# A change to a kernel

A Trainium2 kernel in raw Bass. Each change is traced through the code before it is run; then its result is given, and at the end why.

## The inputs

From the reference program:

~~~python
D_MODEL = 1024
BATCH = 1
SEQ = 512
DEPTH = 2
N_MIXERS = 2
N_POOL_LAYERS = (DEPTH + 1) // 2
N_ATTN_LAYERS = DEPTH // 2
POOL_WINDOWS = (2, 4, 8, 16)
N_POOL_GROUPS = len(POOL_WINDOWS)
POOL_GC = D_MODEL // N_POOL_GROUPS
HEAD_DIM = 64
N_HEADS = D_MODEL // HEAD_DIM
N_KV_HEADS = 4
N_GROUPS = N_HEADS // N_KV_HEADS
WINDOW = 128
BLOCK = 128
QKV_DIM = (N_HEADS + 2 * N_KV_HEADS) * HEAD_DIM
D_FF = 2816
CONV_W = 3
RMS_EPS = 1e-6
DEPTH_2 = 1
N_MIXERS_2 = 4
D_FF_2 = 4 * D_MODEL
CONV_KERNEL = 31
SHORT_CONV = 3
FOX_HEADS = 16
FOX_HEAD_DIM = D_MODEL // FOX_HEADS
Q_BLOCK = 128
GLA_HEADS = 4
GLA_DK = D_MODEL // 2
GLA_DV = D_MODEL
GLA_DK_HEAD = GLA_DK // GLA_HEADS
GLA_DV_HEAD = GLA_DV // GLA_HEADS
GLA_GATE_RANK = 16
GLA_TAU = 16.0
GLA_CHUNK = 64
_drawn_inputs = setup_inputs
def setup_inputs(seed=0):
    out = dict(first_inputs(seed))
    for name, value in second_inputs(seed + 1).items():
        if name != "x":
            out[name + "_2"] = value
    return out
def setup_inputs(seed=0):
    import zlib
    import numpy as np
    out = dict(_drawn_inputs(seed))
    spreads = {}
    factors = {'attn_b_qkv': 3.691,
     'attn_sinks': 3.156,
     'ffn_conv_b': 3.04,
     'a_b_in_2': 4.511,
     'a_ln_b_2': 5.132,
     'a_b_out_2': 3.093}
    for name, (base, spread) in spreads.items():
        noise = np.random.default_rng([zlib.crc32(name.encode()), seed]).standard_normal(out[name].shape)
        drawn = base * np.exp(spread * noise) if base else spread * noise
        out[name] = jnp.asarray(drawn.astype(out[name].dtype))
    for name, factor in factors.items():
        out[name] = (out[name] * factor).astype(out[name].dtype)
    return out
~~~

## The kernel

This version passes the check below. Parts that the changes do not touch are left out, as marked.

~~~python
from contextlib import ExitStack
import numpy as np
import concourse.bass as bass
from concourse import mybir
F32 = mybir.dt.float32
F32R = mybir.dt.float32r
ALU = mybir.AluOpType
ACT = mybir.ActivationFunctionType
AX_X = mybir.AxisListType.X
P = 128
D = 1024
T = 512
C = D // P
NBLK = T // P
EPS = 1e-6
WINDOWS = (2, 4, 8, 16)
PAD = max(WINDOWS)
HEADS, KV, HD = 16, 4, 64
REP = HEADS // KV
FF_PAIRS = 2816 // P
FF_PARTS = (8, 8, 6)
MLP_PARTS = (8, 8, 8, 8)
TAPS = 31
PE_TAPS = (10, 8, 8, 8, 8, 8, 14, 12)
SHIFTS = 2
GROUP = P // SHIFTS
GATE_AT = 5
DIAGS = 3
POOL_TAPS = (11, 11, 11, 11, 11, 11, 10, 5)
LATE_TAPS = (4, 5, 6, 6, 6, 6, 0, 0)
PARTS = 6
SLOTS = 4
AHEAD = 3
KT = 8
MASKED = -1.0e30
OVERLAY = 17584
MIX_STEPS = 16
VEC_PARTS = [("pool_b", C), ("pool_scale", C), ("g_mix0", C), ("g_mix1", C), ("g_ffn0", C), ("g_ffn1", C),
             ("g_final", C), ("g_mix2", C), ("g_mlp2", C), ("b_qkv", 12), ("b_in", 2 * C), ("conv_b", C),
             ("ln_g", C), ("ln_b", C), ("b_out", C), ("sinks", HEADS), ("glu", 2 * FF_PAIRS * 8),
             ("conv_w", C * TAPS)]
VEC = {}
_at = 0
for _name, _n in VEC_PARTS:
    VEC[_name] = _at
    _at += _n
VEC_COLS = _at
CST_DIST, CST_INV, CST_ID = 0, 2 * P, 2 * P + PAD
CST_COLS = CST_ID + P
SLOPE = [float(np.float32(2.0 ** (-8.0 / HEADS * (h + 1)))) for h in range(HEADS)]
QKV_ORDER = (8, 10, 0, 1, 2, 3, 9, 11, 4, 5, 6, 7)
FIRST_UNITS = 6
STEPS = [(pr, n, ih) for pr in range(2) for n in range(NBLK) for ih in range(2)]
QKV_SLOT_TILES, WO_SLOT_TILES = 7, 8
WO_SLOT = 7
WO_HALVES = [(kh, th, c) for kh in range(2) for th in range(2) for c in range(C)]
SPLIT_SLOT = {0: (9,), 1: (10,), 2: (11,), 4: (12,), 5: (13,), 6: (14,), 7: (15,), 12: (16,), 13: (17,), 14: (18,), 15: (19,)}
QKV_EVICT_SLOT = {1: 6, 3: 8}
QKV_EVICT_EARLY = {3: 7, 5: 9, 6: 10, 7: 11}
QKV_OUT_SLOT = {2: 6, 3: 7, 4: 8, 5: 9, 6: 10, 7: 11}
V1_SLOT = 4
HALF_SLOT = 16
class Phase:
    def __init__(self, name, weights, units, tiles, unit, chain):
        self.name, self.weights, self.units, self.tiles = name, weights, units, tiles
        self.unit, self.chain = unit, chain
        self.end_chain = chain + (2 * units if name == "pool" else units)
def plan(w):
    phases, unit, chain = {}, 0, 0
    def add(name, weights, units, tiles):
        nonlocal unit, chain
        phases[name] = ph = Phase(name, weights, units, tiles, unit, chain)
        unit, chain = unit + units, ph.end_chain
    def add_mlp(kind, parts, per_part):
        order = [("up", 0)]
        for q in range(1, len(parts)):
            order += [("up", q), ("down", q - 1)]
        order.append(("down", len(parts) - 1))
        for what, q in order:
            if what == "up":
                add(f"{kind}_up{q}", w[f"{kind}_up{q}"], per_part * parts[q], C)
            else:
                add(f"{kind}_down{q}", w[f"{kind}_down{q}"], C, parts[q])
    add("pool", w["pool"], 4, 4)
    add_mlp("ffn0", FF_PARTS, 2)
    add("qkv", w["qkv"], 12, C)
    add("wo", w["wo"], C, C)
    add_mlp("ffn1", FF_PARTS, 2)
    add("ain", w["ain"], 2 * C, C)
    add("aout", w["aout"], C, C)
    add_mlp("mlp", MLP_PARTS, 1)
    return phases, unit, chain
def row(t, c):
    if isinstance(c, int):
        return t[:, c, :]
    return t[:, bass.ds(c, 1), :].rearrange("p o n -> p (o n)")
def col(t, e):
    return t[:, e:e + 1] if isinstance(e, int) else t[:, bass.ds(e, 1)]
def run(eng, step, n, peel_first=False, peel_last=False):
    lo, hi = int(peel_first), n - int(peel_last)
    if peel_first:
        step(0)
    if hi - lo == 1:
        step(lo)
    elif hi > lo:
        with eng.Fori(lo, hi) as i:
            step(i)
    if peel_last:
        step(n - 1)
def build(nc, xT, vec_in, cst_in, w_in, out):
    ph, UNITS, CHAINS = plan(w_in)
    order = list(ph.values())
    with ExitStack() as ctx:
        def sb(name, shape, dt=F32, scope=ctx):
            return scope.enter_context(nc.sbuf_tensor(name, shape, dt))
        def sem(name):
            return ctx.enter_context(nc.semaphore(name))
# ... lines 118 to 147 left out
        with ExitStack() as own:
            hv = sb("hv", [P, C, T], F32, own)
            hc = sb("hc", [P, 2, TAPS - 1 + T], F32, own)
            dg = sb("dg", [P, DIAGS, max(PE_TAPS) // SHIFTS, SHIFTS, GROUP], F32, own)
            tapped = sb("tapped", [P, PARTS, T], F32, own)
            shifted = sb("shifted", [P, 2, SHIFTS, max(PE_TAPS) - SHIFTS + T], F32, own)
        sb("overlay", [P, OVERLAY])
        res = sb("res", [P, C, T])
# ... lines 156 to 170 left out
        gate = sb("gate", [P, 2, T])
        prod = sb("prod", [P, 2, T])
        bank = [ctx.enter_context(nc.psum_tensor(f"bank{b}", [P, T], F32)) for b in range(8)]
        acc = bank[0:4]
        norm = bank[4:6]
        taps = bank[5]
        x_in = [sem(f"x_in{q}") for q in range(4)]
        head_loaded = sem("head_loaded")
# ... lines 179 to 195 left out
        near_steps = sem("near_steps")
        mix_steps = sem("mix_steps")
        mixed_act = sem("mixed_act")
        mixed_dve = sem("mixed_dve")
        mean_ready = sem("mean_ready")
        res_biased = sem("res_biased")
        pooled = sem("pooled")
        tap2_done = sem("tap2_done")
        tap1_done = sem("tap1_done")
        tap0_done = sem("tap0_done")
        gate_ready = sem("gate_ready")
        prod_ready = sem("prod_ready")
        act_hi = sem("act_hi")
        act_lo = sem("act_lo")
        qkv_ready = sem("qkv_ready")
        vT_done = sem("vT_done")
        v_ready = sem("v_ready")
        scores_done = sem("scores_done")
        wo_done = sem("wo_done")
        wo_free = sem("wo_free")
        q_scales = sem("q_scales")
        biased = sem("biased")
        max_steps = sem("max_steps")
        exp_done = sem("exp_done")
        den_steps = sem("den_steps")
        pT_done = sem("pT_done")
        pT_ready = sem("pT_ready")
        pv_done = sem("pv_done")
        p_scaled = sem("p_scaled")
        o_hi = sem("o_hi")
        o_lo = sem("o_lo")
        x2_ready = sem("x2_ready")
        sig_ready = sem("sig_ready")
        hc_ready = sem("hc_ready")
        hc_shifted = [sem(f"hc_shifted{b}") for b in range(2)]
        pairs_loaded = sem("pairs_loaded")
        diag_ready = sem("diag_ready")
        conv_done = sem("conv_done")
        tapped_ready = sem("tapped_ready")
        tapped_steps = sem("tapped_steps")
        tap_steps = sem("tap_steps")
        late_steps = sem("late_steps")
        hv_ready = sem("hv_ready")
        mean_done = sem("mean_done")
        xc_ready = sem("xc_ready")
        xcsq_ready = sem("xcsq_ready")
        early_pair = sem("early_pair")
        late_sums = sem("late_sums")
        sqsum_done = sem("sqsum_done")
        ln_scaled = sem("ln_scaled")
        ln_silu = sem("ln_silu")
        ln_hi = sem("ln_hi")
        ln_lo = sem("ln_lo")
        stored = sem("stored")
        ident = cst[:, CST_ID:CST_ID + P]
        def v(name, e=0):
            return col(vec, VEC[name] + e)
        qb, qs = pbs, q_scale
        dist = cst[:, CST_DIST:CST_DIST + 2 * P]
        def o_at(t, s):
            pr, n, ih = STEPS[s]
            return t[:, 4 * pr:4 * pr + 4, n * P:(n + 1) * P].rearrange("p (h i) q -> p h i q", h=2)[:, :, ih, :]
        def wo_unit_end(j):
            return WO_HALVES[j][1] == 1 and WO_HALVES[j][2] % 2 == 1
        def wo_ends(j):
            return sum(wo_unit_end(i) for i in range(j + 1))
        def wait_wo_evicted(eng, j):
            if wo_unit_end(j):
                eng.wait_ge(acc_free, ph["wo"].chain + wo_ends(j))
            else:
                eng.wait_ge(wo_free, j + 1 - wo_ends(j))
        def square_of(c):
            return sq[:, c] if c < 2 else tmp[:, c - 2] if c < 6 else gate[:, c - 6]
        on = slice(PAD, PAD + P + PAD)
        NORMS = ["pool", "ffn0", "qkv", "ffn1", "ain", "mlp"]
        GAIN = {"pool": "g_mix0", "ffn0": "g_ffn0", "qkv": "g_mix1", "ffn1": "g_ffn1", "mlp": "g_mlp2"}
        X = {"ffn0": 0, "qkv": C, "ffn1": 2 * C, "ain": 4 * C, "mlp": 5 * C}
        SS = {"ffn0": 1, "qkv": 10, "ffn1": 19, "ain": 36, "mlp": 36 + 17}
        SQ = {"ffn0": 0, "qkv": 8, "ffn1": 16, "ain": 32, "mlp": 48}
        ND = {"ffn0": 0, "qkv": 1, "ffn1": 2, "ain": 3, "mlp": 5}
        RR = {"pool": 0, "ffn0": 1, "qkv": 2, "ffn1": 3, "ain": 4, "mlp": 7}
        pair0, act0 = {}, {}
        pairs = acts = 0
        for name in ph:
            kind, _, part = name.rpartition("_up")
            if kind.startswith("ffn"):
                pair0[name], act0[name] = pairs, acts
                pairs, acts = pairs + FF_PARTS[int(part)], acts + FF_PARTS[int(part)]
            elif kind == "mlp":
                act0[name] = acts
                acts += MLP_PARTS[int(part)]
        def used(unit):
            return 2 * unit + 2 if isinstance(unit, int) and unit < 4 else unit + 5
        def loads(base, i, k):
            return 16 * (i + (base + k) // SLOTS + 1)
        block = ctx.enter_context(nc.Block())
        @block.sync
        def _(sp):
            def load(p, i, k):
                unit = p.unit + SLOTS * i + k
                if isinstance(unit, int) and unit < SLOTS:
                    free, at = None, unit - p.unit
                elif isinstance(i, int):
                    free, at = unit - SLOTS + 1, SLOTS * i + k
                else:
                    free, at = sp.snap(unit - SLOTS + 1), sp.snap(SLOTS * i + k)
                if free is None and k:
                    sp.wait_ge(x_in[k], 16)
                if p.name == "ain":
# ... lines 305 to 310 left out
            def load_qkv(p, e):
                sp.wait_ge(lo_done, p.unit + e - SLOTS + 1)
                sp.dma_start(raw[:, e % SLOTS, :], p.weights[QKV_ORDER[e]]).then_inc(w_loaded[e % SLOTS], 16)
            def load_wo(p, e):
                kh, c = e // SLOTS, 2 * (e % SLOTS)
                sp.wait_ge(lo_done, p.unit + e - SLOTS + 1)
                sp.dma_start(raw[:, e % SLOTS, :].rearrange("p (c n) -> p c n", c=2),
                             p.weights[c:c + 2, :, 4 * kh * P:4 * (kh + 1) * P].rearrange("c p n -> p c n"))\
                    .then_inc(w_loaded[e % SLOTS], 16)
            def load_pairs():
                w, i = VEC["conv_w"], CST_ID
                for s in range(SHIFTS):
                    rows = slice(s * GROUP, (s + 1) * GROUP)
                    sp.dma_start(pair_id[rows, :], cst_in[0:GROUP, i:i + GROUP]).then_inc(pairs_loaded, 16)
                    for g in range(SHIFTS):
                        n = C * TAPS - s
                        sp.dma_start(pair_w[rows, g, 0:n], vec_in[g * GROUP:(g + 1) * GROUP, w + s:w + s + n])\
                            .then_inc(pairs_loaded, 16)
            def shift_hc(c):
                n = PE_TAPS[c] - SHIFTS + T
                sp.wait_ge(hc_ready, c + 2)
                if c >= 2:
                    sp.wait_ge(conv_done, c - 1)
                for g in range(SHIFTS):
                    for s in range(SHIFTS):
                        sp.dma_start(shifted[s * GROUP:(s + 1) * GROUP, c % 2, g, 0:n],
                                     hc[g * GROUP:(g + 1) * GROUP, c % 2, s:s + n]).then_inc(hc_shifted[c % 2], 16)
            def load_conv_stage():
                ain, aout = ph["ain"], ph["aout"]
                shifts = {min(2 * c + KT - 1, 2 * C + SLOTS): c for c in range(C)}
                for n in range(ain.units + aout.units):
                    p, e = (ain, n) if n < ain.units else (aout, n - ain.units)
                    load(p, e // SLOTS, e % SLOTS)
                    if n in shifts:
                        shift_hc(shifts[n])
# ... lines 346 to 361 left out
        def _(pool):
# ... lines 363 to 365 left out
            for g in range(4):
                pool.wait_ge(near_steps, g + 2)
                nc.gpsimd.tensor_tensor(near[:, g + 1, on], near[:, g, on],
                                        near[:, g, PAD - (1 << g):2 * PAD + P - (1 << g)], ALU.add)\
                    .then_inc(near_steps, 1)
            def add_squares(name):
                per = 2 if name == "ain" else 1
                for n in range(per * C):
                    which, buf = (n % 2, n % 2) if name == "ain" else (0, n % 2)
                    pool.wait_ge(sq_ready, SQ[name] + n + 1)
                    pool.wait_ge(ssum_ready, SS[name] + n + 1)
                    nc.gpsimd.tensor_tensor(ssum[:, which, :], ssum[:, which, :], sq[:, buf, :], ALU.add)\
                        .then_inc(ssum_ready, 1)
            add_squares("ffn0")
# ... lines 380 to 394 left out
            for c in range(C):
                if c >= 2:
                    pool.wait_ge(hv_ready, c - 1)
                for k in range(1, POOL_TAPS[c]):
                    a = tapped[:, made % PARTS, :] if k == 1 else prod[:, c % 2, :]
# ... lines 400 to 406 left out
            pool.wait_ge(xcsq_ready, 4)
            nc.gpsimd.tensor_tensor(square_of(2), square_of(2), square_of(3), ALU.add).then_inc(early_pair, 1)
            add_squares("mlp")
        @block.tensor
        def _(pe):
            def three(out_, hi, lo, mh, ml, first, last):
                nc.tensor.matmul(out_, hi, mh, start=first, stop=False)
                nc.tensor.matmul(out_, hi, ml, start=False, stop=False)
                return nc.tensor.matmul(out_, lo, mh, start=False, stop=last)
            def chain(p, i, k, hi, lo):
                chain_no = p.chain + SLOTS * i + k
                pe.wait_ge(lo_done, p.unit + SLOTS * i + k + 1)
                pe.wait_ge(acc_free, chain_no - 3)
                for t in range(p.tiles):
                    w = slice(t * P, (t + 1) * P)
                    mm = three(acc[k][:], whi[:, k, w], wlo[:, k, w], hi[:, t, :], lo[:, t, :],
                               t == 0, t == p.tiles - 1)
                mm.then_inc(chain_done, 1)
# ... lines 425 to 440 left out
            def sum_features(name, which=0):
                adds = 17 if name in ("ain", "ffn1") else 9
                pe.wait_ge(ssum_ready, SS[name] + adds)
                if which == 0:
                    pe.wait_ge(rms_ready, RR[name])
                nc.tensor.matmul(norm[which][:], ones[:], ssum[:, which, :], start=True, stop=True)\
                    .then_inc(norm_done, 1)
            def project(name, first, peel_last=False):
                p = ph[name]
                def step(i):
                    peeled = first is not None and isinstance(i, int) and i == 0
                    n = 2 if peeled else 0
                    if peeled:
                        first_chains(name, first, n)
                    for k in range(n, SLOTS):
                        chain(p, i, k, xh, xl)
                run(pe, step, p.units // SLOTS - int(peel_last), peel_first=first is not None)
            def down(name, buf, acts_before):
                p = ph[name]
                pe.wait_ge(act_lo, acts_before + p.tiles)
                run(pe, lambda i: [chain(p, i, k, ahi[:, buf], alo[:, buf]) for k in range(SLOTS)],
                    C // SLOTS)
            def feed_forward(kind, parts):
                for q in range(len(parts)):
                    project(f"{kind}_up{q}", kind if q == 0 else None)
                    if q:
                        down(f"{kind}_down{q - 1}", (q - 1) % 2, act0[f"{kind}_up{q - 1}"])
                q = len(parts) - 1
                down(f"{kind}_down{q}", q % 2, act0[f"{kind}_up{q}"])
# ... lines 470 to 483 left out
            def token_sums(g):
                pe.wait_ge(pair_summed, g + 1)
                for b in range(NBLK):
                    mm = nc.tensor.matmul(norm[0][:, 0:NBLK], square_of(2 * g)[:, b * P:(b + 1) * P], pick[:, b, :],
                                          start=(g == 0 and b == 0), stop=(g == 3 and b == NBLK - 1))
                if g == 3:
                    mm.then_inc(sqsum_done, 1)
# ... lines 491 to 520 left out
            def keys(n):
                return P if n == 0 else 0
# ... lines 523 to 536 left out
            def transposes(s):
                n = STEPS[s][1]
                pe.wait_ge(p_scaled, s + 1)
                if s >= 1:
                    pe.wait_ge(pT_ready, s)
                for b in range(keys(n) // P, 2):
                    for j in range(REP):
                        mm = nc.tensor.transpose(bank[4 + b][:, j * P:(j + 1) * P],
                                                 prob[:, s % 3, j, b * P:(b + 1) * P], ident)
                mm.then_inc(pT_done, 1)
# ... lines 547 to 561 left out
            def value_transposes(pr):
                pe.wait_ge(qkv_ready, 8 if pr else 2)
                if pr:
                    pe.wait_ge(v_ready, 1)
                for n in range(NBLK):
                    mm = nc.tensor.transpose(bank[7][:, n * P:(n + 1) * P],
                                             qkvT[:, 10 + pr, n * P:(n + 1) * P], ident)
                mm.then_inc(vT_done, 1)
            def qkv_tile(x):
                u, t = FIRST_UNITS + x // C, x % C
                k, w = u % SLOTS, slice(t * P, (t + 1) * P)
                if t == 0:
                    pe.wait_ge(lo_done, p.unit + u + 1)
                    pe.wait_ge(acc_free, p.chain + u - 1)
                mm = three(acc[u % 2][:], whi[:, k, w], wlo[:, k, w], xh[:, t, :], xl[:, t, :], t == 0, t == C - 1)
                if t == C - 1:
                    mm.then_inc(chain_done, 1)
            def wo_tile(x):
# ... lines 580 to 586 left out
                if t == 0:
# ... lines 588 to 591 left out
                    elif last_pass and c in (2, 3):
                        pe.wait_ge(biased, REP * len(STEPS))
                    else:
                        wait_wo_evicted(pe, j - 4 if last_pass and c >= 4 else j - 2)
                mm = three(at[:, 0:2 * P], whi[:, k, w], wlo[:, k, w], ohi[:, 4 * kh + t, tok_],
                           olo[:, 4 * kh + t, tok_], t == 0, t == 3)
# ... lines 598 to 600 left out
            def dense(s):
                if s < WO_SLOT:
                    for _, x in zip(range(QKV_SLOT_TILES), qkv_left):
                        qkv_tile(x)
                else:
                    for _ in range(WO_SLOT_TILES):
                        wo_tile(next(wo_left))
# ... lines 608 to 628 left out
            for x in wo_left:
                wo_tile(x)
            wait_wo_evicted(pe, len(WO_HALVES) - 3)
            feed_forward("ffn1", FF_PARTS)
            p = ph["ain"]
            def convolve(c):
# ... lines 635 to 637 left out
                if c >= 2:
                    pe.wait_ge(hv_ready, c - 1)
                pairs = PE_TAPS[c] // SHIFTS
                for q in range(pairs):
# ... lines 642 to 646 left out
            def feature_sum(c):
                if c == 0:
                    pe.wait_ge(rms_ready, RR["ain"] + 2)
                pe.wait_ge(hv_ready, c + 1)
                mm = nc.tensor.matmul(norm[0][:], ones[:], hv[:, c, :], start=(c == 0), stop=(c == C - 1))
                if c == C - 1:
                    mm.then_inc(mean_done, 1)
# ... lines 654 to 684 left out
        def _(act):
            def split_hi(base, i, k, tiles=KT):
                if isinstance(i, int) and base + SLOTS * i + k >= UNITS:
                    return
                s, unit = k % SLOTS, base + SLOTS * i + k
                act.wait_ge(w_loaded[s], loads(base, i, k))
                if not (isinstance(unit, int) and unit < SLOTS):
                    act.wait_ge(chain_done, used(unit - SLOTS))
                nc.scalar.activation(whi[:, s, 0:tiles * P], raw[:, s, 0:tiles * P], ACT.Copy)\
                    .then_inc(hi_done, 1)
# ... lines 695 to 710 left out
            def root(name, which=0):
                act.wait_ge(norm_done, ND[name] + 1)
                nc.scalar.activation(rms[:], norm[which][:], ACT.Sqrt, scale=1.0 / D, bias=eps[:, 0:1])\
                    .then_inc(rms_ready, 1)
            def finish(name, norm_name, reads_done):
                p = ph[name]
                def step(i):
                    for k in range(SLOTS):
                        split_hi(p.unit, i, k + AHEAD)
                        act.wait_ge(acc_free, p.chain + SLOTS * i + k + 1)
                        prepare(norm_name, SLOTS * i + k, k % 2, reads_done)
                run(act, step, C // SLOTS)
            def plain(name, peel_last=False):
                p = ph[name]
                run(act, lambda i: [split_hi(p.unit, i, k + AHEAD) for k in range(SLOTS)], p.units // SLOTS,
                    peel_last=peel_last)
# ... lines 727 to 751 left out
            def mlp_up(name, buf, first, buffer_free):
                p, act_base = ph[name], act0[name]
                def step(i):
                    for k in range(SLOTS):
                        split_hi(p.unit, i, k + AHEAD)
                        if first and isinstance(i, int) and i == 0 and k == 0:
                            root(first)
                        act.wait_ge(prod_ready, act_base + SLOTS * i + k + 1)
                        act.wait_ge(chain_done, buffer_free)
                        nc.scalar.activation(row(ahi[:, buf], SLOTS * i + k), tmp[:, k, :], ACT.Copy)\
                            .then_inc(act_hi, 1)
                run(act, step, p.units // SLOTS, peel_first=bool(first))
            def feed_forward(kind, parts, layer, next_norm):
                n = len(parts)
                for q in range(n):
                    up = f"{kind}_up{q}"
                    free = ph[f"{kind}_down{q - 2}"].end_chain if q >= 2 else ph[up].chain
                    if kind == "mlp":
                        mlp_up(up, q % 2, kind if q == 0 else None, free)
                    else:
                        ffn_up(up, layer, q % 2, kind if q == 0 else None, free)
                    if q:
                        plain(f"{kind}_down{q - 1}")
                if next_norm:
                    finish(f"{kind}_down{n - 1}", next_norm, ph[f"{kind}_up{n - 1}"].end_chain)
                else:
                    plain(f"{kind}_down{n - 1}", peel_last=True)
# ... lines 779 to 789 left out
            def square(c):
                if c % 2 == 0:
                    act.wait_ge(x_in[c // 2], 16)
                nc.scalar.activation(square_of(c), res[:, c, :], ACT.Square).then_inc(squared, 1)
            def weigh_pooled(g):
                act.wait_ge(w_loaded[g], 16)
                nc.scalar.activation(wg[:, g, 0, :].rearrange("p (o n) -> p o n", o=2),
                                     raw[:, g, 0:4 * P].rearrange("p (o t n) -> p o t n", o=2, t=2)[:, :, 0, :],
                                     ACT.Copy, scale=v("g_mix0", 2 * g)).then_inc(hi_done, 1)
            def bias_residual(c):
                act.wait_ge(chain_done, 2 * (c // 2) + 2)
                nc.scalar.activation(res[:, c, :], res[:, c, :], ACT.Identity, bias=col(pbs, c))\
                    .then_inc(res_biased, 1)
            def weigh_mixed(b):
                nc.scalar.activation(mixed[:, b], mix[:, 1 if b == 0 else 0], ACT.Copy, scale=rinv4[:, b:b + 1])\
                    .then_inc(mixed_act, 1)
# ... lines 806 to 831 left out
            def qkv_out(u):
                m = QKV_ORDER[u]
                act.wait_ge(acc_free, p.chain + u + 1)
                if m < C:
                    act.wait_ge(q_scales, 2)
                    nc.scalar.activation(row(qkvT, m), tmp[:, u % SLOTS, :], ACT.Identity, bias=qb[:, m:m + 1],
                                         scale=qs[:, m:m + 1]).then_inc(qkv_ready, 1)
                else:
                    nc.scalar.activation(row(qkvT, m), tmp[:, u % SLOTS, :], ACT.Identity, bias=v("b_qkv", m))\
                        .then_inc(qkv_ready, 1)
            def copy_v(pr):
                act.wait_ge(vT_done, pr + 1)
                nc.scalar.activation(vt[:, :, pr, :], bank[7][:].rearrange("p (n d) -> p n d", n=NBLK),
                                     ACT.Copy).then_inc(v_ready, 1)
            def exps(s):
                k0 = P if STEPS[s][1] == 0 else 0
                act.wait_ge(max_steps, 2 * (s + 1))
                for i in range(REP):
                    a = prob[:, s % 3, i, k0:2 * P]
                    nc.scalar.activation(a, a, ACT.Exp, bias=stat[:, 1, s, i:i + 1],
                                         accum_out=stat[:, 3, s, i:i + 1])
                nc.scalar.activation(stat[:, 4, s, :], stat[:, 2, s, :], ACT.Exp).then_inc(exp_done, 1)
            def copy_pT(s):
                b0 = 1 if STEPS[s][1] == 0 else 0
                act.wait_ge(pT_done, s + 1)
                if s >= 2:
                    act.wait_ge(pv_done, s - 1)
                for b in range(b0, 2):
                    last = nc.scalar.activation(pT[:, s % 2, b, :], bank[4 + b][:], ACT.Copy)
                last.then_inc(pT_ready, 1)
            def out_hi(s):
                act.wait_ge(pv_done, s + 1)
                nc.scalar.activation(o_at(ohi, s), bank[6][:, 0:2 * P].rearrange("p (j q) -> p j q", j=2), ACT.Copy)\
                    .then_inc(o_hi, 1)
            def prepare_half(m):
                th, c = divmod(m, C)
                at = slice(th * 2 * P, (th + 1) * 2 * P)
                wait_wo_evicted(act, len(WO_HALVES) - 2 * C + m)
                act.wait_ge(ssum_ready, SS["ffn1"] + m)
                act.wait_ge(chain_done, ph["qkv"].end_chain)
                nc.scalar.activation(xh[:, c, at], res[:, c, at], ACT.Copy, scale=v("g_ffn1", c)).then_inc(xh_ready, 1)
                nc.scalar.activation(sq[:, m % 2, at], res[:, c, at], ACT.Square).then_inc(sq_ready, 1)
# ... lines 874 to 905 left out
            def diagonals(c):
                if c >= DIAGS:
                    act.wait_ge(conv_done, c - DIAGS + 1)
                if c == 0:
                    act.wait_ge(pairs_loaded, 16 * SHIFTS * (SHIFTS + 1))
                for q in range(PE_TAPS[c] // SHIFTS):
                    e = c * TAPS + SHIFTS * q
                    for g in range(SHIFTS):
                        last = nc.scalar.activation(dg[:, c % DIAGS, q, g, :], pair_id[:], ACT.Copy,
                                                    scale=pair_w[:, g, e:e + 1])
                last.then_inc(diag_ready, 1)
            def products(c, ks):
                for k in ks:
                    n = sum(POOL_TAPS[:c]) + k
                    if n >= PARTS:
                        m = n - PARTS
                        cm = next(j for j in range(C) if m < sum(POOL_TAPS[:j + 1]))
                        act.wait_ge(tapped_steps, sum(POOL_TAPS[:cm]) - cm + max(m - sum(POOL_TAPS[:cm]), 1))
                    tap = PE_TAPS[c] + k
                    nc.scalar.activation(tapped[:, n % PARTS, :], hc[:, c % 2, tap:tap + T], ACT.Identity,
                                         scale=v("conv_w", c * TAPS + tap),
                                         bias=v("conv_b", c) if k == 0 else 0.0).then_inc(tapped_ready, 1)
# ... lines 928 to 956 left out
            for c in range(C):
                act.wait_ge(xc_ready, c + 1)
                nc.scalar.activation(square_of(c), hv[:, c, :], ACT.Square).then_inc(xcsq_ready, 1)
            act.wait_ge(sqsum_done, 2)
            nc.scalar.activation(rms[:], norm[1][:], ACT.Sqrt, scale=1.0 / D, bias=eps[:, 0:1]).then_inc(rms_ready, 1)
            for c in range(C):
# ... lines 963 to 965 left out
                act.wait_ge(ln_silu, c + 1)
                nc.scalar.activation(yhi[:, c, :], hv[:, c, :], ACT.Copy).then_inc(ln_hi, 1)
            finish("aout", "mlp", ph["ain"].end_chain)
            feed_forward("mlp", MLP_PARTS, None, None)
        @block.vector
        def _(dve):
            V = nc.vector
            def split_lo(base, i, k, tiles=KT):
                if isinstance(i, int) and base + SLOTS * i + k >= UNITS:
                    return
                s = k % SLOTS
                dve.wait_ge(hi_done, base + SLOTS * i + k + 1)
                V.tensor_tensor(wlo[:, s, 0:tiles * P], raw[:, s, 0:tiles * P],
                                whi[:, s, 0:tiles * P].bitcast(F32), ALU.subtract).then_inc(lo_done, 1)
            def prepare(name, c):
                gain = col(gfm, c) if name == "ain" else v(GAIN[name], c)
                dve.wait_ge(xh_ready, X[name] + c + 1)
                V.scalar_tensor_tensor(row(xl, c), row(res, c), gain, row(xh, c).bitcast(F32),
                                       op0=ALU.mult, op1=ALU.subtract).then_inc(xl_ready, 1)
            def invert(name, k0):
                dve.wait_ge(rms_ready, RR[name] + 1)
                V.reciprocal(rinv[:], rms[:]).then_inc(rinv_ready, 1)
                if name in SS:
                    V.memset(ssum[:], 0.0).then_inc(ssum_ready, 1)
                dve.wait_ge(rinv_ready, k0)
            def add_residual(p, i, k):
                c = SLOTS * i + k
                dve.wait_ge(chain_done, p.chain + c + 1)
                V.tensor_tensor(row(res, c), acc[k][:], row(res, c), ALU.add).then_inc(acc_free, 1)
            def finish(name, norm_name, out_bias=None):
                p = ph[name]
                def step(i):
                    for k in range(SLOTS):
                        c = SLOTS * i + k
                        if out_bias:
# ... lines 1001 to 1004 left out
                            V.scalar_tensor_tensor(row(res, c), acc[k][:], v(out_bias, c), row(res, c),
                                                   op0=ALU.add, op1=ALU.add).then_inc(acc_free, 1)
                        else:
                            add_residual(p, i, k)
# ... lines 1009 to 1011 left out
            def plain_down(name, peel_last=False):
                p = ph[name]
                def step(i):
                    for k in range(SLOTS):
                        split_lo(p.unit, i, k + AHEAD)
                        add_residual(p, i, k)
                run(dve, step, C // SLOTS, peel_last=peel_last)
            def ffn_up(name, layer, buf, first, rinv_count):
                p = ph[name]
                pair_base, act_base, q0 = pair0[name], act0[name], pair0[name] % FF_PAIRS
                def step(i):
                    for b in range(2):
# ... lines 1024 to 1032 left out
                        for shift, done, before in ((1, tap1_done, tap2_done), (0, tap0_done, tap1_done)):
                            for j in range(2):
                                k = 2 * b + j
                                dve.wait_ge(before, 2 * pair + j + 1)
                                V.scalar_tensor_tensor(tmp[:, k, :], u[:, k, shift:shift + T],
                                                       col(vec, par + 4 * j + shift), tmp[:, k, :],
                                                       op0=ALU.mult, op1=ALU.add).then_inc(done, 1)
                        split_lo(p.unit, i, 2 * b + 1 + AHEAD)
                        dve.wait_ge(gate_ready, pair + 1)
# ... lines 1042 to 1048 left out
            def mlp_up(name, buf, first, rinv_count):
                p, act_base = ph[name], act0[name]
                def step(i):
                    for k in range(SLOTS):
# ... lines 1053 to 1059 left out
                        V.scalar_tensor_tensor(tmp[:, k, :], u[:, k, 2:2 + T], 0.0, u[:, k, 2:2 + T],
                                               op0=ALU.max, op1=ALU.mult).then_inc(prod_ready, 1)
                        dve.wait_ge(act_hi, a + 1)
                        V.tensor_tensor(row(alo[:, buf], SLOTS * i + k), tmp[:, k, :],
# ... lines 1064 to 1066 left out
            def feed_forward(kind, parts, layer, next_norm, rinv_count):
                n = len(parts)
                for q in range(n):
                    if kind == "mlp":
                        mlp_up(f"{kind}_up{q}", q % 2, kind if q == 0 else None, rinv_count)
                    else:
                        ffn_up(f"{kind}_up{q}", layer, q % 2, kind if q == 0 else None, rinv_count)
                    if q:
                        plain_down(f"{kind}_down{q - 1}")
                if next_norm:
                    finish(f"{kind}_down{n - 1}", next_norm)
                else:
                    plain_down(f"{kind}_down{n - 1}", peel_last=True)
# ... lines 1080 to 1101 left out
            def weigh_pooled(g):
                dve.wait_ge(hi_done, g + 1)
                V.tensor_scalar(wg[:, g, 1, :].rearrange("p (o n) -> p o n", o=2),
                                raw[:, g, 0:4 * P].rearrange("p (o t n) -> p o t n", o=2, t=2)[:, :, 1, :],
                                v("g_mix0", 2 * g + 1), None, ALU.mult).then_inc(lo_done, 1)
            def pair_squares(g):
                dve.wait_ge(squared, 2 * g + 2)
                V.tensor_tensor(square_of(2 * g), square_of(2 * g), square_of(2 * g + 1), ALU.add)\
                    .then_inc(pair_summed, 1)
            def evict_pooled(n):
                g, h = divmod(n, 2)
                dve.wait_ge(chain_done, n + 1)
                V.tensor_copy(zT[:, g, 2 * h:2 * h + 2, :], acc[n % 4][:].rearrange("p (b d) -> p b d", b=2))\
                    .then_inc(acc_free, 1)
            def window_weights():
                dve.wait_ge(near_steps, 6)
                for g, win in enumerate(WINDOWS):
                    V.scalar_tensor_tensor(mix[:, 0, g, :], near[:, g + 1, on], 1.0 / win, near[:, 0, on],
                                           op0=ALU.mult, op1=ALU.subtract).then_inc(mix_steps, 1)
                for g, win in enumerate(WINDOWS):
                    e = win - 1
                    V.tensor_tensor(mix[:, 1, g, 0:e], near[:, g + 1, PAD:PAD + e], cst[:, CST_INV:CST_INV + e],
                                    ALU.mult).then_inc(mix_steps, 1)
                dve.wait_ge(mix_steps, 8)
                for g, win in enumerate(WINDOWS):
                    e = win - 1
                    V.tensor_copy(mix[:, 1, g, e:], mix[:, 0, g, e:]).then_inc(mix_steps, 1)
                    V.tensor_tensor(mix[:, 1, g, 0:e], mix[:, 1, g, 0:e], near[:, 0, PAD:PAD + e], ALU.subtract)\
                        .then_inc(mix_steps, 1)
            def weigh_mixed(b):
                V.tensor_scalar(mixed[:, b], mix[:, 0], rinv4[:, b:b + 1], None, ALU.mult).then_inc(mixed_dve, 1)
            def add_pooled(c):
                dve.wait_ge(mean_ready, c + 1)
                dve.wait_ge(res_biased, c + 1)
                V.scalar_tensor_tensor(res[:, c, :], bank[4 + c % 4][:], v("pool_scale", c), res[:, c, :],
                                       op0=ALU.mult, op1=ALU.add).then_inc(pooled, 1)
            weigh_pooled(0)
            weigh_pooled(1)
# ... lines 1140 to 1170 left out
            def qkv_evict(u):
                dve.wait_ge(chain_done, p.chain + u + 1)
                if u >= SLOTS:
                    dve.wait_ge(qkv_ready, u - SLOTS + 1)
                V.tensor_tensor(tmp[:, u % SLOTS, :], acc[u % SLOTS if u < FIRST_UNITS else u % 2][:], rinv[:],
                                ALU.mult).then_inc(acc_free, 1)
            def front(s):
# ... lines 1178 to 1182 left out
                for half in range(2):
                    for i in range(2):
                        j, h = 2 * half + i, 8 * pr + REP * half + 2 * ih + i
                        V.tensor_tensor_reduce(out=prob[:, s % 3, j, k0:2 * P],
                                               in0=acc[2 + half][:, i * 2 * P + k0:(i + 1) * 2 * P],
                                               in1=dist[:, k0:2 * P], scale=SLOPE[h], scalar=v("sinks", h),
                                               op0=ALU.add, op1=ALU.max, accum_out=stat[:, 0, s, j:j + 1])\
                            .then_inc(biased, 1)
                dve.wait_ge(biased, REP * (s + 1))
# ... lines 1192 to 1196 left out
            def denominators(s):
                dve.wait_ge(exp_done, s + 1)
                V.tensor_tensor(stat[:, 4, s, :], stat[:, 3, s, :], stat[:, 4, s, :], ALU.add).then_inc(den_steps, 1)
                dve.wait_ge(den_steps, 2 * s + 1)
                V.reciprocal(stat[:, 5, s, :], stat[:, 4, s, :]).then_inc(den_steps, 1)
            def out_lo(s):
                dve.wait_ge(o_hi, s + 1)
                V.tensor_tensor(o_at(olo, s), bank[6][:, 0:2 * P].rearrange("p (j q) -> p j q", j=2),
                                o_at(ohi, s).bitcast(F32), ALU.subtract).then_inc(o_lo, 1)
            def prepare_half(m):
                th, c = divmod(m, C)
                at = slice(th * 2 * P, (th + 1) * 2 * P)
                dve.wait_ge(xh_ready, X["ffn1"] + m + 1)
                V.scalar_tensor_tensor(xl[:, c, at], res[:, c, at], v("g_ffn1", c), xh[:, c, at].bitcast(F32),
                                       op0=ALU.mult, op1=ALU.subtract).then_inc(xl_ready, 1)
            def wo_add(j):
                kh, th, c = WO_HALVES[j]
                if wo_unit_end(j):
                    dve.wait_ge(chain_done, wo.chain + wo_ends(j))
                else:
                    dve.wait_ge(wo_done, j + 1 - wo_ends(j))
                at = acc[j % 2 + 2 * (kh == 1 and th == 1 and c % 4 >= 2)]
                half = res[:, c, th * 2 * P:(th + 1) * 2 * P]
                V.tensor_tensor(half, at[:, 0:2 * P], half, ALU.add)\
                    .then_inc(acc_free if wo_unit_end(j) else wo_free, 1)
            last = len(STEPS) - 1
            dve.wait_ge(vec_loaded, 16)
            dve.wait_ge(cst_loaded, 16)
            dve.wait_ge(q_scales, 1)
            V.tensor_tensor(qb[:], vec[:, VEC["b_qkv"]:VEC["b_qkv"] + C], qs[:], ALU.mult)\
                .then_inc(q_scales, 1)
            for m in range(FIRST_UNITS):
                split_lo(p.unit, 0, m + AHEAD)
                if m == 0:
                    invert("qkv", 3)
                qkv_evict(m)
            for s in range(last + 4):
                if s in QKV_EVICT_EARLY:
                    qkv_evict(QKV_EVICT_EARLY[s])
                if s > WO_SLOT:
                    wo_add(2 * (s - 1 - WO_SLOT) + 1)
                if 0 <= s - 1 <= last:
                    denominators(s - 1)
                if s <= last:
                    front(s)
                if s >= 3:
                    out_lo(s - 3)
                if s in QKV_EVICT_SLOT:
                    qkv_evict(QKV_EVICT_SLOT[s])
                for m in SPLIT_SLOT.get(s, ()):
                    split_lo(p.unit, 0, m)
                if s >= WO_SLOT:
                    wo_add(2 * (s - WO_SLOT))
                if s >= HALF_SLOT:
                    prepare_half(2 * (s - HALF_SLOT))
                    prepare_half(2 * (s - HALF_SLOT) + 1)
            wo_add(2 * (last + 3 - WO_SLOT) + 1)
            for m in range(2 * (last + 4 - HALF_SLOT), 2 * C):
                if m >= C:
                    wo_add(len(WO_HALVES) - 2 * C + m)
                    if m in (C + 1, C + 3, C + 5):
                        split_lo(wo.unit, 0, C + (m - C) // 2)
                prepare_half(m)
            feed_forward("ffn1", FF_PARTS, 1, "ain", 4)
            p = ph["ain"]
            V.memset(hc[:, :, 0:TAPS - 1], 0.0).then_inc(hc_ready, 1)
            LATE_START = 2
            def own_taps(c):
                return range(PE_TAPS[c] + POOL_TAPS[c], TAPS - LATE_TAPS[c])
            def late_taps(c):
                return range(TAPS - LATE_TAPS[c], TAPS)
            def own_tap(c, n, k):
                x, w = hc[:, c % 2, k:k + T], v("conv_w", c * TAPS + k)
                if n == 0:
                    V.tensor_scalar(taps[:], x, w, None, ALU.mult).then_inc(tap_steps, 1)
                    return
                dve.wait_ge(tap_steps, sum(len(own_taps(j)) for j in range(c)) + n)
                V.scalar_tensor_tensor(hv[:, c, :] if n == len(own_taps(c)) - 1 else taps[:], x, w, taps[:],
                                       op0=ALU.mult, op1=ALU.add).then_inc(tap_steps, 1)
            def late_tap(c, n, k):
                x, w, at = hc[:, c % 2, k:k + T], v("conv_w", c * TAPS + k), bank[6 + c % 2][:]
                if n == 0:
                    dve.wait_ge(conv_done, c + 1)
                else:
                    dve.wait_ge(late_steps, sum(LATE_TAPS[:c]) + c + n)
                V.scalar_tensor_tensor(at, x, w, at, op0=ALU.mult, op1=ALU.add).then_inc(late_steps, 1)
            def collect(c):
                dve.wait_ge(tapped_steps, sum(POOL_TAPS[:c + 1]) - c - 1)
                dve.wait_ge(tap_steps, sum(len(own_taps(j)) for j in range(c + 1)))
                V.tensor_tensor(hv[:, c, :], prod[:, c % 2, :], hv[:, c, :], ALU.add).then_inc(late_steps, 1)
                dve.wait_ge(late_steps, sum(LATE_TAPS[:c + 1]) + c + 1)
                dve.wait_ge(conv_done, c + 1)
                V.tensor_tensor(hv[:, c, :], bank[6 + c % 2][:], hv[:, c, :], ALU.add).then_inc(hv_ready, 1)
            def evict(c, j):
                k = 2 * (c % 2) + j
                dve.wait_ge(chain_done, p.chain + 2 * c + j + 1)
                V.tensor_tensor(tmp[:, k, :], acc[k][:], rinv[:], ALU.mult).then_inc(acc_free, 1)
            for c in range(C):
                b = c % 2
                if c == 0:
                    split_lo(p.unit, 0, AHEAD)
                    dve.wait_ge(norm_done, ND["ain"] + 2)
                    V.tensor_scalar(rinv[:], norm[0][:], EPS, None, ALU.mult).then_inc(rinv_ready, 1)
                    dve.wait_ge(rinv_ready, 5)
                    V.tensor_tensor(rinv[:], norm[1][:], rinv[:], ALU.add).then_inc(rinv_ready, 1)
                    V.memset(ssum[:], 0.0).then_inc(ssum_ready, 1)
                    dve.wait_ge(rms_ready, RR["ain"] + 1)
                    V.reciprocal(rinv[:], rms[:]).then_inc(rinv_ready, 1)
                    dve.wait_ge(rinv_ready, 7)
                    evict(0, 0)
                evict(c, 1)
                if 0 < c < C - 1:
                    split_lo(p.unit, 0, 2 * c + AHEAD)
                dve.wait_ge(sig_ready, c + 1)
                dve.wait_ge(acc_free, p.chain + 2 * c + 2)
                if c >= 2:
                    dve.wait_ge(tapped_ready, sum(POOL_TAPS[:c - 1]))
                    dve.wait_ge(conv_done, c - 1)
                V.scalar_tensor_tensor(hc[:, b, TAPS - 1:TAPS - 1 + T], tmp[:, 2 * b + 1, :], v("b_in", c),
                                       gate[:, b, :], op0=ALU.add, op1=ALU.mult).then_inc(hc_ready, 1)
                dve.wait_ge(hc_ready, c + 2)
                own, late = own_taps(c), late_taps(c - 1) if c else []
                for n in range(max(len(own), len(late) + LATE_START)):
                    if n < len(own):
                        own_tap(c, n, own[n])
                    if n == 2 and c < C - 1:
                        split_lo(p.unit, 0, 2 * c + 1 + AHEAD)
                    if n == GATE_AT and c < C - 1:
                        evict(c + 1, 0)
                    if 0 <= n - LATE_START < len(late):
                        late_tap(c - 1, n - LATE_START, late[n - LATE_START])
                if c:
                    collect(c - 1)
            collect(C - 1)
            split_lo(p.unit, 0, 2 * C - 2 + AHEAD)
            dve.wait_ge(mean_done, 1)
            for c in range(C):
                V.scalar_tensor_tensor(hv[:, c, :], norm[0][:], -1.0 / D, hv[:, c, :],
                                       op0=ALU.mult, op1=ALU.add).then_inc(xc_ready, 1)
            for n, (c, e) in enumerate(((4, 5), (6, 7), (4, 6))):
                dve.wait_ge(xcsq_ready, 6 if n == 0 else C)
                if n == 2:
                    dve.wait_ge(late_sums, 2)
                V.tensor_tensor(square_of(c), square_of(c), square_of(e), ALU.add).then_inc(late_sums, 1)
            split_lo(p.unit, 0, 2 * C - 1 + AHEAD)
            dve.wait_ge(rms_ready, RR["mlp"])
            V.reciprocal(rinv[:], rms[:]).then_inc(rinv_ready, 1)
            dve.wait_ge(rinv_ready, 8)
            for c in range(C):
                V.tensor_tensor(hv[:, c, :], hv[:, c, :], rinv[:], ALU.mult).then_inc(ln_scaled, 1)
                if c >= 2:
                    dve.wait_ge(ln_hi, c - 1)
                    V.tensor_tensor(ylo[:, c - 2, :], hv[:, c - 2, :], yhi[:, c - 2, :].bitcast(F32),
                                    ALU.subtract).then_inc(ln_lo, 1)
            for c in (C - 2, C - 1):
                dve.wait_ge(ln_hi, c + 1)
                V.tensor_tensor(ylo[:, c, :], hv[:, c, :], yhi[:, c, :].bitcast(F32), ALU.subtract)\
                    .then_inc(ln_lo, 1)
            V.reciprocal(r1[:], r1[:]).then_inc(rinv_ready, 1)
            dve.wait_ge(rinv_ready, 9)
            finish("aout", "mlp", out_bias="b_out")
            feed_forward("mlp", MLP_PARTS, None, None, 10)
def _units(w):
    k, n = w.shape
    return np.ascontiguousarray(w.reshape(k // P, P, n // P, P).transpose(2, 1, 0, 3).reshape(n // P, P, k))
def _cols(v_):
    return v_.reshape(-1, P).T
def kernel(**inputs):
    import concourse.bacc as _bacc
    from concourse.bass_utils import run_bass_kernel_spmd as _run
    a = {k: np.asarray(t) for k, t in inputs.items()}
    w = {}
    w["pool"] = np.ascontiguousarray(
        a["pool_w"][0].reshape(4, 2, P, 2, P).transpose(0, 2, 3, 1, 4).reshape(4, P, 4 * P))
    for layer in range(2):
        wi = a["ffn_w_in"][layer].reshape(D, 2, FF_PAIRS, P).transpose(0, 2, 1, 3).reshape(D, -1)
        at = 0
        for q, n in enumerate(FF_PARTS):
            w[f"ffn{layer}_up{q}"] = _units(wi[:, 2 * at * P:2 * (at + n) * P])
            w[f"ffn{layer}_down{q}"] = _units(a["ffn_w_out"][layer][at * P:(at + n) * P])
# ... lines 1377 to 1379 left out
    def by_head(t):
        return t.reshape(t.shape[:-1] + (HEADS, HD))[..., heads, :].reshape(t.shape)
# ... lines 1382 to 1387 left out
    at = 0
    for q, n in enumerate(MLP_PARTS):
        w[f"mlp_up{q}"] = _units(a["mlp_w1_2"][0][:, at * P:(at + n) * P])
        w[f"mlp_down{q}"] = _units(a["mlp_w2_2"][0][at * P:(at + n) * P])
# ... lines 1392 to 1412 left out
    aps = {k: nc.dram_tensor(k, t.shape, F32, kind="ExternalInput").ap() for k, t in arrays.items()}
    out = nc.dram_tensor("outT", (P, C, T), F32, kind="ExternalOutput").ap()
# ... lines 1415 to 1419 left out
~~~

## The check

Each version is built for the chip and then run in the instruction-level simulator with its race detector on. The run must end, and the outputs must be finite and agree with the reference within bounds. A version can fail by a data race, a semaphore race, a deadlock, NaN or inf, wrong values, a read of memory that it has not written, or a refusal by the build. The simulator fills memory that was never written with NaN and refuses most reads of bytes that still belong to an earlier tile.

## Change 1, to the kernel above

~~~diff
--- before.py
+++ after.py
@@ -21,13 +21,14 @@
 FF_PARTS = (8, 8, 6)
 MLP_PARTS = (8, 8, 8, 8)
 TAPS = 31
-PE_TAPS = (10, 8, 8, 8, 8, 8, 14, 12)
+PE_TAPS = (8, 6, 6, 8, 8, 8, 14, 18)
 SHIFTS = 2
 GROUP = P // SHIFTS
-GATE_AT = 5
+GATE_AT = 8
 DIAGS = 3
-POOL_TAPS = (11, 11, 11, 11, 11, 11, 10, 5)
-LATE_TAPS = (4, 5, 6, 6, 6, 6, 0, 0)
+POOL_TAPS = (11, 11, 11, 10, 10, 10, 9, 5)
+LATE_TAPS = (0, 6, 10, 13, 13, 13, 8, 0)
+LATE_START = (2, 2, 2, 0, 0, 0, 0, 6)
 PARTS = 6
 SLOTS = 4
 AHEAD = 3
@@ -235,6 +236,7 @@
         tapped_steps = sem("tapped_steps")
         tap_steps = sem("tap_steps")
         late_steps = sem("late_steps")
+        own_added = sem("own_added")
         hv_ready = sem("hv_ready")
         mean_done = sem("mean_done")
         xc_ready = sem("xc_ready")
@@ -1260,7 +1262,6 @@
             feed_forward("ffn1", FF_PARTS, 1, "ain", 4)
             p = ph["ain"]
             V.memset(hc[:, :, 0:TAPS - 1], 0.0).then_inc(hc_ready, 1)
-            LATE_START = 2
             def own_taps(c):
                 return range(PE_TAPS[c] + POOL_TAPS[c], TAPS - LATE_TAPS[c])
             def late_taps(c):
@@ -1278,15 +1279,19 @@
                 if n == 0:
                     dve.wait_ge(conv_done, c + 1)
                 else:
-                    dve.wait_ge(late_steps, sum(LATE_TAPS[:c]) + c + n)
+                    dve.wait_ge(late_steps, sum(LATE_TAPS[:c]) + n)
                 V.scalar_tensor_tensor(at, x, w, at, op0=ALU.mult, op1=ALU.add).then_inc(late_steps, 1)
             def collect(c):
+                part = prod[:, c % 2, :]
                 dve.wait_ge(tapped_steps, sum(POOL_TAPS[:c + 1]) - c - 1)
-                dve.wait_ge(tap_steps, sum(len(own_taps(j)) for j in range(c + 1)))
-                V.tensor_tensor(hv[:, c, :], prod[:, c % 2, :], hv[:, c, :], ALU.add).then_inc(late_steps, 1)
-                dve.wait_ge(late_steps, sum(LATE_TAPS[:c + 1]) + c + 1)
+                if own_taps(c):
+                    dve.wait_ge(tap_steps, sum(len(own_taps(j)) for j in range(c + 1)))
+                    V.tensor_tensor(hv[:, c, :], part, hv[:, c, :], ALU.add).then_inc(own_added, 1)
+                    part = hv[:, c, :]
+                    dve.wait_ge(own_added, sum(1 for j in range(c + 1) if own_taps(j)))
+                dve.wait_ge(late_steps, sum(LATE_TAPS[:c + 1]))
                 dve.wait_ge(conv_done, c + 1)
-                V.tensor_tensor(hv[:, c, :], bank[6 + c % 2][:], hv[:, c, :], ALU.add).then_inc(hv_ready, 1)
+                V.tensor_tensor(hv[:, c, :], bank[6 + c % 2][:], part, ALU.add).then_inc(hv_ready, 1)
             def evict(c, j):
                 k = 2 * (c % 2) + j
                 dve.wait_ge(chain_done, p.chain + 2 * c + j + 1)
@@ -1316,15 +1321,15 @@
                                        gate[:, b, :], op0=ALU.add, op1=ALU.mult).then_inc(hc_ready, 1)
                 dve.wait_ge(hc_ready, c + 2)
                 own, late = own_taps(c), late_taps(c - 1) if c else []
-                for n in range(max(len(own), len(late) + LATE_START)):
-                    if n < len(own):
-                        own_tap(c, n, own[n])
+                steps = [(own_tap, c, n, k) for n, k in enumerate(own)]
+                for n, k in enumerate(late):
+                    steps.insert(min(LATE_START[c] + 2 * n + 1, len(steps)), (late_tap, c - 1, n, k))
+                for n, (tap, e, m, k) in enumerate(steps):
                     if n == 2 and c < C - 1:
                         split_lo(p.unit, 0, 2 * c + 1 + AHEAD)
-                    if n == GATE_AT and c < C - 1:
+                    if n == min(GATE_AT, len(steps) - 1) and c < C - 1:
                         evict(c + 1, 0)
-                    if 0 <= n - LATE_START < len(late):
-                        late_tap(c - 1, n - LATE_START, late[n - LATE_START])
+                    tap(e, m, k)
                 if c:
                     collect(c - 1)
             collect(C - 1)
~~~

### Trace

1. The hunks in order.
- Constants: `PE_TAPS` (sizes `dg`, `shifted`, the PE loop), `GATE_AT` 5→8, `POOL_TAPS`, `LATE_TAPS`, and a module-level tuple `LATE_START`.
- New semaphore `own_added`.
- The local `LATE_START = 2` is removed.
- `late_tap`: the `late_steps` threshold loses its `+ c`.
- `collect`: the first add is conditional and increments `own_added`; the second add takes `part` (`hv` or `prod`). It touches banks 6 and 7.
- Main loop: a merged list `steps` replaces the two-index loop; the places of `split_lo` and `evict(c + 1, 0)` move.

2. Do the taps partition 0..30 for each c? PE / pool / own / late:
- c=0: 8, 11, 12 (19..30), 0.
- c=1: 6, 11, 8 (17..24), 6.
- c=2: 6, 11, 4 (17..20), 10.
- c=3, 4, 5: 8, 10, 0 (`range(18, 18)`), 13.
- c=6: 14, 9, 0 (`range(23, 23)`), 8.
- c=7: 18, 5, 8 (23..30), 0.

Each row sums to 31, with no gap or overlap. All `PE_TAPS` are even, so `PE_TAPS[c] // SHIFTS` loses none.

3. Do the buffers hold 18 taps? `dg` goes from 3·7·2·64·4 = 10752 to 3·9·2·64·4 = 13824 bytes. `shifted` goes from 4·524·4 = 8384 to 4·528·4 = 8448. With `hv` 16384, `hc` 4336 and `tapped` 12288, the printed `own` scope totals 55280 bytes. `OVERLAY` is 17584·4 = 70336, so 15056 bytes are spare and the tensors after it do not depend on this scope. `shift_hc(7)` copies n = 528 columns from s ≤ 1, ending at 529 of 542. `diagonals(7)` writes q = 0..8 of nine. All in bounds.

4. `late_steps` counts. Late taps are now the only printed increments. For c=1, taps n=1..5 wait for 0+n. For c=2, n=1 waits for 6+1 = 7. For c=3, n=12 waits for 16+12 = 28. `collect(3)` waits for 29, `collect(6)` for 50, and `collect(7)` for 50 with no further late tap. Collects run in order, each after its own late taps are issued, so every value is reachable and exact. `collect(0)` waits for 0, which is true at once. The old `+ c` compensated for the increment that moved to `own_added`, so the two edits match.

5. `own_added`: incremented for c = 0, 1, 2, 7, waited at 1, 2, 3, 4. In those cases `part = hv[:, c, :]` is read only after the wait, which closes the DVE read-after-write through SBUF that the Trainium skill's Vector engine page warns the DRAIN does not cover. The preceding `tap_steps` waits are 12, 20, 24 and 32, equal to the running own counts; for c=7, `own_tap` n=1 waits for 24+1.

6. With no own taps, does anything read unwritten `hv`? For c=3 `part` stays `prod[:, 1, :]`, and the only add is bank 7 + `prod` → `hv[:, 3, :]`. One input is PSUM and one SBUF, legal for VectorE. `prod` is ordered by `tapped_steps` ≥ sum(11, 11, 11, 10) − 4 = 39, matching POOL_TAPS − 1 pool additions per c. Could the pool overwrite `prod` early? It waits `hv_ready` ≥ c−1 before c≥2: for c=5 that is 4, meaning `collect(3)`'s final add has finished. The increment sits on the very instruction that now reads `prod`, so the moved read is covered.

7. The merged list by hand.
- c=0: 12 own; split at 2, evict at 8.
- c=1: 8 own, late(0) empty; evict at min(8, 7) = 7.
- c=2: 4 own, 6 late. Inserts go to 3, 5, 6, 7, 8, 9, giving o0 o1 o2 l0 o3 l1..l5, ten steps.
- c=3: own empty, late(2) has 10. Insert positions are min(2n+1, n) = n, so order is kept; evict at 8.
- c=4, 5, 6: 13 late taps each.
- c=7: own 8, late(6) 8. l0 goes to 7, l1 to 9, the rest are appended, sixteen steps.

Relative order survives in both families, so no tap waits on one behind it. Every c<7 has at least 8 steps, so split and evict each happen exactly once.

8. Are reused buffers safe? `late_tap(c-1)` reads `hc[:, (c-1)%2]` in iteration c; that buffer is rewritten in iteration c+1, after `collect(c-1)` waited for all late taps. ACT's reads are covered by `tapped_ready` and the shift DMAs by `conv_done` ≥ c−1 before the `hc` write. For bank 6+(c%2), `convolve(c+2)` waits `hv_ready` ≥ c+1, so it follows `collect(c)`. `late_tap` n=0 waits `conv_done` ≥ c+1, ordering PE's write before the DVE access. The `taps` bank 5 passes from c=2 directly to c=7: `collect(2)` waited for `tap_steps` 24, so the last reader has finished.

9. Can the new order deadlock? `evict(c + 1, 0)` already followed the first late tap; for c=2..6 it now follows more of them, and these need only `conv_done` and each other. The real novelty is c=3..6: `late_tap(c-1, 0)` comes at index 0, before `split_lo(2c+4)` at index 2, whereas formerly the split went first. Does `convolve(c-1)` need that split? Take c=4: `convolve(3)` needs `hv_ready` 2 (`collect(1)`, done in iteration 2), diagonals (`conv_done` 1), and shifts. `shift_hc(3)` follows load 13, which needs lo up to unit 9, while lo through unit 11 is already issued. Units 10 and 11 are thus available to PE too. Only a PE order that places chain 12 ahead of `convolve(3)` would close a cycle; that order is in left-out lines, and nothing printed shows one.

10. ACT and Pool progress. `products` computes its slot reuse from `POOL_TAPS` itself: n=6 waits for consumer m=0 via max(0, 1) = 1. For c=3, n=33 gives m=27, in cm=2, so the wait is 22−2+5 = 25; pool reaches it after `collect(0)`. The DVE wait `tapped_ready` ≥ sum(POOL_TAPS[:c−1]) needs only products through c−2. No cycle appears in the printed edges.

11. Weighing. Tap coverage, counts, slot reuse and bounds all hold. The riskiest new access is `collect` reading `prod` in the final add for c=3..6; it is closed by `pool.wait_ge(hv_ready, c - 1)` against that add's `hv_ready` increment. The residual risk is the moved `split_lo` against an unseen PE order, which would be a deadlock. The forecast is that the version passes.

Verdict before the run: it passes the check (chance of passing: 85 in 100).

### Result

The version passed the check.

## Why change 1 passed

A near version deadlocked:

~~~text
DeadlockException: Deadlock detected!
simulate(): machine quiescent with 6 timeline(s) still parked — deadlock:
  Core 0: DVE waits for an instruction of its own.
  The program has branches, so an instruction said to be still to come may never run.
  Core 0: DVE is stuck at I-11241 (EventSemaphore, just before kernel.py:1320): acc_free (Sem114) is 169 and must be >= 170. DVE I-11262 (TensorTensor, kernel.py:1298) would add 1, but comes 11 instructions after this wait, on the same engine; 53 more instructions would add to it.
[cut]
~~~

From that version to this one:

~~~diff
--- before.py
+++ after.py
@@ -1328,5 +1328,5 @@
                     if n == 2 and c < C - 1:
                         split_lo(p.unit, 0, 2 * c + 1 + AHEAD)
-                    if n == GATE_AT and c < C - 1:
+                    if n == min(GATE_AT, len(steps) - 1) and c < C - 1:
                         evict(c + 1, 0)
                     tap(e, m, k)
~~~

The place that could most easily break is the eviction of the next channel's first chain. Iteration c+1 issues `evict(c + 1, 1)` and then waits `dve.wait_ge(acc_free, p.chain + 2 * c + 2)` (c being its own index), which counts both evictions. So `evict(c + 1, 0)` must have been issued in iteration c.

With the new tap counts, `steps` has 12 entries for c=0 but only 8 for c=1: own taps 17..24, and `late_taps(0)` is `range(31, 31)`, empty. The indices are 0..7, so a test `n == GATE_AT` with `GATE_AT = 8` is false throughout c=1, and `evict(2, 0)` is skipped. `n == min(GATE_AT, len(steps) - 1)` gives 7 there and keeps it. For c=2..6 the lists have 10, 10, 13, 13 and 13 steps, so index 8 exists.

The near version differs only in that line. Its message fits: `acc_free` is 169 where 170 is needed, one eviction short, and the next increment is a later DVE instruction behind the wait on the same queue. The message does not name c, but the count does: the chains before `ain` number 8 + 68 + 12 + 8 + 68 = 164, and `p.chain + 2 * c + 2` = 170 gives c=2. The rule, that an instruction cannot be reached past a blocked wait on its own engine, comes from the code and the message. The wait counts themselves were lowered consistently: `late_steps` lost the collect increments together with `+ c`.

On a chip. No chip run of this version is shown, and a pass in the simulator leaves that open.

The trace in hindsight. The forecast was right. Step 7 decided it: "evict at min(8, 7) = 7" for c=1, with every c<7 having at least 8 steps. It named no failure of the unclamped test, and step 11 ranked the `prod` read as riskiest instead, so the real edge was closed only in passing.

Step 3's byte sums recount to 55280 and 15056. Step 9 rested on left-out PE order; the pass settles that doubt for the simulator. Step 8's `convolve(c+2)` wait recounts to `hv_ready` ≥ c+1. Step 4 miscounts: `sum(LATE_TAPS[:7])` is 63, so `collect(6)` and `collect(7)` wait for 63, not 50; its conclusion stands, since 63 late taps are issued by then.

To carry over. When a change shortens an unrolled list of steps and a needed action is placed by equality with a fixed index, count the list's length for each iteration and check that the index is reached, since a later count on the same engine may wait for the skipped action.
